# A change to a kernel

A Trainium2 kernel in raw Bass. Each change is traced through the code before it is run; then its result is given, and at the end why.

## The inputs

From the reference program:

~~~python
D_MODEL = 1024
BATCH = 1
SEQ = 1024
DEPTH = 1
DEC_BATCH = 8
DEC_SEQ = 1
PAST_LEN = 8192
PAGE_SIZE = 128
N_META = 16
MIX_WIDTH = D_MODEL
CONV_CH = MIX_WIDTH // 2
CONV_WIDTH = 3
RET_HEADS = 4
QK_DIM = (MIX_WIDTH // 2) // RET_HEADS
V_DIM = (MIX_WIDTH // 2) // RET_HEADS
RET_WIDTH = RET_HEADS * V_DIM
CHUNK = 128
D_FF = 4 * D_MODEL
ROPE_BASE = 10000.0
EPS = 1e-6
IN_WIDTHS = (CONV_CH, CONV_CH, CONV_CH, RET_HEADS * QK_DIM, RET_HEADS * QK_DIM, RET_WIDTH, RET_WIDTH)
IN_TOTAL = sum(IN_WIDTHS)
SPLITS = tuple(int(s) for s in np.cumsum(IN_WIDTHS)[:-1])
kernel_name = "hymba_conv_retention_decode_step"
_drawn_inputs = setup_inputs
def setup_inputs(seed: int = 0) -> dict:
    key = jax.random.key(seed)
    ks = jax.random.split(key, 16)
    f32 = jnp.float32
    return {
        "x_prompt": jax.random.normal(ks[0], (BATCH, SEQ, D_MODEL), f32),
        "x_sample": jax.random.normal(ks[1], (DEC_BATCH, DEC_SEQ, D_MODEL), f32),
        "cache_conv": jax.random.normal(ks[2], (DEPTH, DEC_BATCH, CONV_WIDTH - 1, CONV_CH), f32),
        "state_ret": 0.5 * jax.random.normal(ks[3], (DEPTH, DEC_BATCH, RET_HEADS, QK_DIM, V_DIM), f32),
        "meta_tokens": jax.random.normal(ks[4], (N_META, D_MODEL), f32),
        "norm_mix": 1.0 + 0.02 * jax.random.normal(ks[5], (DEPTH, D_MODEL), f32),
        "w_in": jax.random.normal(ks[6], (DEPTH, D_MODEL, IN_TOTAL), f32) * D_MODEL ** -0.5,
        "conv_w": jax.random.normal(ks[7], (DEPTH, CONV_WIDTH, CONV_CH), f32) * CONV_WIDTH ** -0.5,
        "w_out": jax.random.normal(ks[8], (DEPTH, MIX_WIDTH, D_MODEL), f32) * MIX_WIDTH ** -0.5,
        "norm_mlp": 1.0 + 0.02 * jax.random.normal(ks[9], (DEPTH, D_MODEL), f32),
        "w_up": jax.random.normal(ks[10], (DEPTH, D_MODEL, D_FF), f32) * D_MODEL ** -0.5,
        "w_down": jax.random.normal(ks[11], (DEPTH, D_FF, D_MODEL), f32) * D_FF ** -0.5,
        "norm_final": 1.0 + 0.02 * jax.random.normal(ks[12], (D_MODEL,), f32),
    }
def setup_inputs(seed=0):
    import zlib
    import numpy as np
    out = dict(_drawn_inputs(seed))
    spreads = {}
    factors = {'norm_mlp': 3.573, 'norm_final': 2.859}
    for name, (base, spread) in spreads.items():
        noise = np.random.default_rng([zlib.crc32(name.encode()), seed]).standard_normal(out[name].shape)
        drawn = base * np.exp(spread * noise) if base else spread * noise
        out[name] = __import__('jax').numpy.asarray(drawn.astype(out[name].dtype))
    for name, factor in factors.items():
        out[name] = (out[name] * factor).astype(out[name].dtype)
    return out
~~~

## The kernel

This version passes the check below. Parts that the changes do not touch are left out, as marked.

~~~python
from contextlib import ExitStack
import concourse.bass as bass
import numpy as np
from concourse import mybir
from concourse.alu_op_type import AluOpType as ALU
F32 = mybir.dt.float32
F32R = mybir.dt.float32r
ACT = mybir.ActivationFunctionType
P = 128
D = 1024
META = 16
SEQ = 1024
# ... lines 13 to 40 left out
HALF = (COLS - META) // 2
TQ = HALF // 2
SEQ_OUT = [(n, l) for n in range(KT) for l in ((0, 1) if n < 4 else (1, 0))]
GROUPS = len(SEQ_OUT)
A_OP = ((0, 0), 1, (0, 1), 2, 0, (1, 1), 3)
BANK = (0, 1, 0, 1, 2, 1, 2)
STARTS = (True, True, False, False, True, False, False)
UNITS = DFF // P // 2
LASTU = UNITS - 1
BLOCKS = 8
DN = [(b, n, (0, 1)) for b in range(BLOCKS) for n in range(4 if b < BLOCKS - 1 else 1)] + [(BLOCKS - 1, n, (t,)) for t in range(2) for n in range(1, 4)]
ND = len(DN)
NW = 4 * BLOCKS
FINAL_AT = {(NW, 3): 0, (NW + 1, 0): 1, (NW + 1, 5): 2, (NW + 2, 3): 3}
NORM_AT = {(NW + 1, 1): 0, (NW + 1, 3): 1, (NW + 2, 1): 2, (NW + 2, 6): 3}
def dn_slot(wi):
    return wi - NW + 4 if wi >= NW - 2 else 1 if wi > 4 and wi % 2 else 0
ACC = [[(4, 1), (5, 1), (6, 1), (7, 1)], [(0, 1), (7, 0), (1, 1), (2, 1)], [(0, 0), (3, 1), (1, 0), (2, 0)], [(3, 0), (4, 0), (5, 0), (6, 0)]]
OF_STEP = (None, 1, 0, 3, 3, 2, 1)
FIRST_AT = (2, 3, 4, 6)
# ... lines 61 to 68 stand in the diff
def unit_cols(n, t):
    return wide(t) if n < 2 else wide(t, CONV0) if n < 4 else narrow(t)
def narrow(t):
# ... lines 72 to 80 stand in the diff
    return half - 15 if 15 <= half <= 15 + XT else None
def tok(i):
    return P * i, min(P * i + P, COLS)
def program(nc, io):
    ctx = ExitStack()
    with ctx:
        place = [16512]
        def at(name, shape, dt, offset):
            return nc.alloc_sbuf_tensor_at(name, [P, *shape], dt, offset=offset)
        def region(size):
            here = place[0]
            place[0] = here + -(-size // 32) * 32
            assert place[0] <= 229344, place[0]
            return here
        def sem(name):
            return ctx.enter_context(nc.semaphore(name))
        W4 = 4 * COLS
# ... lines 98 to 175 left out
        std_row = [at("std_row0", [2, TQ], F32, o2 + 12288), at("std_row1", [2, TQ], F32, O_END)]
# ... lines 177 to 181 left out
        a1 = at("a1", [4, HALF], F32, o2)
# ... lines 183 to 213 left out
        pair = [ctx.enter_context(nc.psum_tensor(f"pair{i}", [P, 2, 512], F32)) for i in range(4)]
        bank = [pair[i // 2][:, i % 2, :] for i in range(8)]
        MAIN = bank[0:3]
        O_B, SC_B, KT_B, S_B, SMP_B = bank[3:8]
        XT_B = [(bank[3], bank[4]), (bank[5], bank[6])]
        x_in = [sem(f"x_in{i}") for i in range(3)]
        raw_in = [sem(f"raw_in{i}") for i in range(4)]
        ident_in, prm_in, tab_in, rope_in = sem("ident_in"), sem("prm_in"), sem("tab_in"), sem("rope_in")
        vs_out, state_in, vbc_in, gain_in = sem("vs_out"), sem("state_in"), sem("vbc_in"), sem("gain_in")
        state_out, S_out, conv_out = sem("state_out"), sem("S_out"), sem("conv_out")
        y_stored = [sem(f"y_stored{i}") for i in range(4)]
        const_set, prm_t, prm_ready = sem("const_set"), sem("prm_t"), sem("prm_ready")
        xT_done, xhi_done, xlo_done = sem("xT_done"), sem("xhi_done"), sem("xlo_done")
        ssqx_done, stdx_done, rstdx_done, diag_done = sem("ssqx_done"), sem("stdx_done"), sem("rstdx_done"), sem("diag_done")
        rope_ready = sem("rope_ready")
        w_gained, w_high, w_ready = sem("w_gained"), sem("w_high"), sem("w_ready")
        main_done, main_read = sem("main_done"), sem("main_read")
        rot_added, q_ready, u_ready, gate_ready = sem("rot_added"), sem("q_ready"), sem("u_ready"), sem("gate_ready")
        conv_done = sem("conv_done")
        score_done, masked, ktok_ready = sem("score_done"), sem("masked"), sem("ktok_ready")
        o_done, o_read, Sinc_done, S_ready = sem("o_done"), sem("o_read"), sem("Sinc_done"), sem("S_ready")
        std_ready, o_normed, yT_done, y_ready = sem("std_ready"), sem("o_normed"), sem("yT_done"), sem("y_ready")
        ksmp_ready, state_dec, state_new = sem("ksmp_ready"), sem("state_dec"), sem("state_new")
        smp_done, smp_read, qsmp_set, qsmp_ready = sem("smp_done"), sem("smp_read"), sem("qsmp_set"), sem("qsmp_ready")
        silu_done, vtail_ready = sem("silu_done"), sem("vtail_ready")
        yhi_done, ylo_done = sem("yhi_done"), sem("ylo_done")
        ctail_done, ctailT_done, crows_ready = sem("ctail_done"), sem("ctailT_done"), sem("crows_ready")
        xs_done, h_done, hsq_done, ssq_done = sem("xs_done"), sem("h_done"), sem("hsq_done"), sem("ssq_done")
        sum_done, std2_done, r_moved, rstd2_done, r_in = sem("sum_done"), sem("std2_done"), sem("r_moved"), sem("rstd2_done"), sem("r_in")
        one_done, t1_done, t2_done, t3_done, t4_done = sem("one_done"), sem("t1_done"), sem("t2_done"), sem("t3_done"), sem("t4_done")
        op_high, op_low = [sem(f"op_high{i}") for i in range(7)], [sem(f"op_low{i}") for i in range(7)]
        h_saved = [sem(f"h_saved{n}") for n in range(KT)]
        up_in, up_sums, up_high, up_ready = [sem("up_in0"), sem("up_in1")], sem("up_sums"), sem("up_high"), sem("up_ready")
        up_done, s1_done, x_copied, up_read = sem("up_done"), sem("s1_done"), sem("x_copied"), sem("up_read")
        up_scaled, mid_set, mid_sums = sem("up_scaled"), sem("mid_set"), sem("mid_sums")
        first_saved, rest_saved = [sem(f"first_saved{i}") for i in range(2)], [sem(f"rest_saved{i}") for i in range(2)]
        c22_saved, c21_saved = [sem(f"c22_saved{i}") for i in range(2)], [sem(f"c21_saved{i}") for i in range(2)]
        dn_in, dn_sums, dn_high, dn_ready = [sem("dn_in0"), sem("dn_in1")], sem("dn_sums"), sem("dn_high"), sem("dn_ready")
        dn_done, dn_read = sem("dn_done"), sem("dn_read")
        mid_in, mid_high, mid_ready = [sem(f"mid_in{j}") for j in range(7)], sem("mid_high"), sem("mid_ready")
        h_back, closed, gathered = [sem(f"h_back{i}") for i in range(4)], sem("closed"), sem("gathered")
        fT_done, fsq_done, fstd_done, frstd_done, f_ready = (sem(n) for n in (
            "fT_done", "fsq_done", "fstd_done", "frstd_done", "f_ready"))
        dve_own, passed = sem("dve_own"), sem("passed")
        def stores(passes, parity):
            return 16 * ((passes + 1 - parity) // 2)
        def wait_alone(engine, semaphore, value):
            engine.wait_ge(semaphore, value)
            engine.sem_inc(passed, 1)
        w_in_t = io["w_in"][0].rearrange("(k p) n -> p k n", p=P)
        w_out_t = io["w_out"][0].rearrange("(k p) n -> p k n", p=P)
        w_up_t = io["w_up"][0].rearrange("(k p) n -> p k n", p=P)
        w_down_t = io["w_down"][0].rearrange("(k p) n -> p k n", p=P)
        xp, xs, meta = io["x_prompt"][0], io["x_sample"], io["meta_tokens"]
        IN_TILES = [K0, Q0, U0, C0, G0, B0]
        K_ORDER = [k for k in range(KT) if k != HEADS - 1] + [HEADS - 1]
        def raw_loaded_in(h, n):
            return 16 * (2 + n // 3) + 32 * h
        def half_bank(i):
            return bank[BANK[i]]
        def out_pair(gi):
            return pair[gi % 3 if gi < 12 else 3 if gi == 12 else (gi - 1) % 3]
        def final_bank(i):
            return pair[(3, 2, 3, 2, 3, 2, 1, 0, 3)[i]]
# ... lines 278 to 284 left out
        def _(sp):
            def load_x(i):
# ... lines 287 to 293 left out
                elif i == XT - 1:
# ... lines 295 to 375 left out
            def load_mid(m):
# ... lines 377 to 384 left out
                if b == 0:
                    sp.wait_ge(up_done, 7 * LASTU + j // 2 + 1)
                elif b == 1:
                    sp.wait_ge(up_done, 7 * UNITS)
                else:
                    sp.wait_ge(dn_done, 28 * (b - 1))
                sp.dma_start(m_raw[b % 2][j][:, :, :], m_dram[2 * b:2 * b + 2, :, j, :].rearrange("u p c -> p u c")).then_inc(mid_in[j], 16)
            def load_h(n, i):
                which = (1, 0, 3, 2)[i]
                f, l = n + 4 * (which // 2), which % 2
                if n:
                    sp.wait_ge(dn_read, 7 * (n - 1) + FIRST_AT[i])
# ... lines 397 to 399 left out
            for q in range(LASTU):
# ... lines 401 to 406 left out
                if q == LASTU - 1:
                    sp.wait_ge(up_ready, 7 * LASTU)
# ... lines 409 to 413 left out
            store_row(LASTU, 0)
# ... lines 415 to 418 left out
            store_row(LASTU, 6)
            store_row(LASTU, 2)
# ... lines 421 to 426 left out
            for wi in range(NW):
                b, n = wi // 4, wi % 4
                if wi + 2 < NW:
# ... lines 430 to 434 left out
                if b < BLOCKS - 1:
                    for j in ((2,), (3, 4), (5, 6), ())[n] if b == 0 else ((0, 1, 2), (3, 4), (5, 6), ())[n]:
                        load_mid(7 * (b + 1) + j)
                if wi == 1:
                    store_sums(LASTU)
            sp.wait_ge(dn_done, 7 * (NW - 4))
# ... lines 441 to 458 left out
        def _(pool):
# ... lines 460 to 474 left out
            def head(h, last):
                for n in range(INUNITS):
                    if n + 2 < INUNITS:
                        gain((n + 2) % 3, raw_loaded_in(h, n + 2), GMIX)
                    elif not last:
                        gain((n + 2) % 3, raw_loaded_in(h + 1, n + 2 - INUNITS), GMIX)
                    if n < 2:
                        for t in range(NT):
                            pool.wait_ge(main_read, G_HEAD * h + (G_IN + NT * n + t + 1))
                            a0, a1 = wide(t)
                            s = (NT * n + t) % 2
                            dst = (k_rot, q_rot)[n]
                            g.tensor_tensor(dst[:, a0:a1], rot1[:, s, 0:a1 - a0], rot2[:, s, 0:a1 - a0], ALU.add).then_inc(rot_added, 1)
# ... lines 488 to 496 left out
                    if n == 2:
                        for t in range(NT):
                            pool.wait_ge(main_read, G_HEAD * h + (G_IN + NT * n + t + 1))
                            a0, a1 = unit_cols(n, t)
                            g.tensor_tensor(u_n[:, a0:a1], u_n[:, a0:a1], rstd_b[:, a0:a1], ALU.mult).then_inc(u_ready, 1)
# ... lines 502 to 510 left out
            def up_sum(u, i):
# ... lines 512 to 526 left out
                elif i == 1:
                    pool.wait_ge(up_sums, 4 * u + 1)
                    g.tensor_tensor(sums[1][:, :], sums[0][:, :], a11, ALU.subtract).then_inc(up_sums, 1)
                elif i == 2:
# ... lines 531 to 562 left out
            def down_low(wi, i):
                n = dn_slot(wi)
                src = dn_raw[wi % 2][:, 2 * A_OP[i][0] + A_OP[i][1], :, :] if i in (0, 2, 5) else dn_s[A_OP[i]][:, :, :]
                pool.wait_ge(dn_high, 7 * wi + i + 1)
                g.tensor_tensor(dn_lo[n][i][:, :, :], src, dn_hi[n][i][:, :, :], ALU.subtract).then_inc(dn_ready, 1)
            for wi in range(NW):
# ... lines 569 to 571 left out
            def close(q):
                b, n, ts = DN[q]
                c0, c1 = TQ * ts[0], TQ * (ts[-1] + 1)
                for which, seen in ((2, 1), (1, 2), (3, 5)):
                    pool.wait_ge(dn_read, 7 * q + (seen if q >= NW else 7))
                    c = acc(n, which)[:, c0:c1]
                    g.tensor_tensor(c, c, a1[:, n, c0:c1], ALU.add).then_inc(closed, 1)
# ... lines 579 to 582 left out
            for q in range(NW - 4, ND):
                close(q)
                if q == NW:
                    pool.wait_ge(closed, 3)
                    gather(0)
                if q >= NW:
                    pool.wait_ge(dn_read, 7 * q + 7)
                    pool.wait_ge(closed, 3 * (q - NW + 5))
                    gather(DN[q][1])
        @block.scalar
        def _(act):
            s = nc.scalar
            def high(slot, dst_slot, used, dst=w_hi):
                if used is not None:
                    act.wait_ge(main_done, used)
                s.activation(dst[:, dst_slot, :], w_raw[:, slot, :], ACT.Copy).then_inc(w_high, 1)
            act.sem_inc(state_out, 16)
            act.sem_inc(S_out, 16)
            def x_high(i):
                c0, c1 = tok(i)
                for hf in range(2):
                    act.wait_ge(xT_done, 2 * i + hf + 1)
                    src = XT_B[i % 2][hf][:, :].rearrange("p (k c) -> p k c", c=P)[:, :, 0:c1 - c0]
                    s.activation(x_hi[:, 4 * hf:4 * hf + 4, c0:c1], src, ACT.Copy).then_inc(xhi_done, 1)
            for i in range(XT):
# ... lines 608 to 610 left out
                if i == 0:
                    act.wait_ge(prm_t, 1)
                    s.activation(prm[:, :], SMP_B[:, 0:PROWS], ACT.Copy).then_inc(prm_ready, 1)
                    act.wait_ge(prm_ready, 1)
                    for u in range(U_IN):
                        act.wait_ge(raw_in[u], 16)
                        for k in (2 * u, 2 * u + 1):
                            ins = s.activation(wv_hi[:, k, :], unit(u, 2)[:, k % 2, :], ACT.Copy, scale=prm[:, GMIX + k:GMIX + k + 1])
# ... lines 619 to 630 left out
            def retention(h, step):
                if step:
# ... lines 633 to 635 left out
                    s.activation(o_tok[0:rows, c, :], O_B[0:rows, 0:P], ACT.Copy)
                    s.activation(O_B[0:rows, P:2 * P], O_B[0:rows, 0:P], ACT.Square, accum_out=ms_o[0:rows, c:c + 1]).then_inc(o_read, 1)
                    act.wait_ge(o_read, 9 * h + c + 1)
                if step < XT:
# ... lines 640 to 643 left out
                    s.activation(k_tok[0:rows, c % 2, :], KT_B[0:rows, 0:P], ACT.Copy,
                                 scale=hsc[0:rows, bass.ds(h, 1), kd:kd + 1].rearrange("p a b -> p (a b)")).then_inc(ktok_ready, 1)
            def y_high(parts, l):
                c0, c1 = cols(l)
                for k0, k1 in parts:
                    ins = s.activation(y_hi[:, k0:k1, l, :], y_raw[:, k0:k1, c0:c1], ACT.Copy)
                ins.then_inc(yhi_done, 1)
            def head(h, last):
                for n in range(INUNITS):
# ... lines 653 to 657 left out
                    for t in range(NT):
# ... lines 659 to 661 left out
                        if j == 4:
                            act.wait_ge(rot_added, 6 * h + 3)
                            s.activation(k_smp, k_rot[:, PROMPT:COLS], ACT.Copy, scale=SCALE).then_inc(ksmp_ready, 1)
                            s.activation(v_tail[0:TAIL, :].unsqueeze(1), v[0:TAIL, XT - 1:XT, bass.ds(h * P, P)], ACT.Copy).then_inc(vtail_ready, 1)
                        if j == 5:
                            wait_alone(act, state_in, 16 * h + 16)
                            s.activation(state[:, :, :], state[:, :, :], ACT.Copy,
                                         scale=hsc[:, bass.ds(h, 1), GAM:GAM + 1].rearrange("p a b -> p (a b)")).then_inc(state_dec, 1)
                        if j == 6:
                            act.wait_ge(rot_added, 6 * h + 6)
                            act.wait_ge(qsmp_set, 1)
                            s.activation(q_smp[:, :, :].rearrange("p a b -> p (a b)")[:, 0:SAMPLES * SAMPLES:SAMPLES + 1],
                                         q_rot[:, PROMPT:COLS], ACT.Copy).then_inc(qsmp_ready, 1)
# ... lines 675 to 679 left out
                        if j == 12:
                            act.wait_ge(smp_done, h + 1)
                            s.activation(o_smp[0:SAMPLES, :], SMP_B[0:SAMPLES, 0:P], ACT.Copy)
# ... lines 683 to 689 left out
                        if n == 4:
                            a0, a1 = narrow(t)
                            wait_alone(act, main_read, G_HEAD * h + (G_IN + j + 1))
                            yg = y_raw[:, bass.ds(4 + h, 1), a0:a1]
# ... lines 694 to 707 left out
            s.activation(c_rows[0:2 + SAMPLES, :], SMP_B[0:2 + SAMPLES, :], ACT.Copy).then_inc(crows_ready, 1)
# ... lines 709 to 719 left out
            def first_block(k):
                if k:
                    act.wait_ge(t1_done, k)
                s.activation(b_one[:, :], hid_half(k, 0), ACT.Copy, scale=gain_at(k)).then_inc(one_done, 1)
            def op_split(i, k):
# ... lines 725 to 731 left out
                src = hid_half(n, 1 if i in (1, 4, 6) else 0)
                if i in (1, 4):
                    s.activation(b_hi[i][:, k, :], src, ACT.Copy).then_inc(op_high[i], 1)
                else:
                    s.activation(b_hi[i][:, k, :], src, ACT.Copy, scale=gain_at(n)).then_inc(op_high[i], 1)
            def block_split(i):
# ... lines 738 to 740 left out
                s.activation(b_hi[i][:, :, :], hid[:, n0:n0 + 4, META:META + HALF], ACT.Copy).then_inc(op_high[i], 1)
            def std_rows(t):
# ... lines 743 to 745 left out
                s.activation(std_row[t][0:1, :, :], pair[3][0:1, :, 0:TQ], ACT.Sqrt, scale=1.0 / D, bias=eps[0:1, :]).then_inc(std2_done, 1)
# ... lines 747 to 751 left out
            def up_split(u, i):
# ... lines 753 to 760 left out
                s.activation(up_hi[i][:, :, :], up_source(u, i), ACT.Copy).then_inc(up_high, 1)
# ... lines 762 to 778 left out
            def down_split(wi, i):
                n = dn_slot(wi)
                if wi == 0:
                    act.wait_ge(up_done, 7 * LASTU + i // 2 + 1)
                elif wi < 5:
                    act.wait_ge(dn_done, 7 * (wi - 1) + i + 1)
                elif wi == 5:
                    act.wait_ge(dn_read, 7 * 4)
                elif n < 2:
                    act.wait_ge(dn_done, 7 * (wi - 2) + i + 1)
                else:
                    act.wait_ge(dn_done, 7 * (NW - 4))
                if i in (0, 2, 5):
                    act.wait_ge(dn_in[wi % 2], 64 * (wi // 2 + 1))
                    src = dn_raw[wi % 2][:, 2 * A_OP[i][0] + A_OP[i][1], :, :]
                else:
                    act.wait_ge(dn_sums, 4 * wi + A_OP[i] + 1)
                    src = dn_s[A_OP[i]][:, :, :]
                s.activation(dn_hi[n][i][:, :, :], src, ACT.Copy).then_inc(dn_high, 1)
            def mid_split(m):
                b, j = m // 7, m % 7
                act.wait_ge(mid_in[j], 16 * (b + 1))
                s.activation(m_hi[b % 2][j][:, :, :], m_raw[b % 2][j][:, :, :], ACT.Copy).then_inc(mid_high, 1)
            def squared(q, which):
                act.wait_ge(up_scaled, 4 * q + which + 1)
                x = (hid_half(0, 0), hid_half(6, 0), hid_half(2, 0), hid_half(3, 1))[which]
# ... lines 805 to 811 stand in the diff
                        if q > 1:
                            squared(q - 1, 3)
                        if q:
                            act.wait_ge(up_read, 5 * q - 1)
                        else:
                            act.wait_ge(t4_done, 1)
                        act.wait_ge(up_done, 7 * q + 1)
                        s.activation(hid_half(0, 1).rearrange("p (t c) -> p t c", c=TQ), pair[0][:, :, 0:TQ], ACT.Copy).then_inc(s1_done, 1)
                        if q == 1:
                            squared(0, 2)
                            squared(0, 3)
                    if q == 0 and i < 2:
                        std_rows(i)
                    if q == 0 and i == 2:
                        act.wait_ge(up_done, 3)
                        act.wait_ge(op_low[3], 1)
                        s.activation(hid_half(0, 0).rearrange("p (t c) -> p t c", c=TQ), pair[0][:, :, 0:TQ], ACT.Copy).then_inc(x_copied, 1)
                    if q and i == 2:
                        squared(q, 0)
                    if q < LASTU:
                        for u, j in SPLITS.get((q, i), ((q + 1, i),)):
                            up_split(u, j)
                    else:
                        if i:
                            mid_split(i - 1)
# ... lines 837 to 843 stand in the diff
                        block_split(3 + 2 * i)
                    if q == 0 and i == 2:
                        for k in range(4):
# ... lines 847 to 865 stand in the diff
                s.activation(sq_f[0:rows, :, :], final_bank(i)[0:rows, :, :], ACT.Square, accum_out=ssq_f[0:rows, i % 2:i % 2 + 1]).then_inc(fsq_done, 1)
                act.wait_ge(fsq_done, i + 1)
                if i >= 2:
                    act.wait_ge(frstd_done, i - 1)
                s.activation(std_f[0:rows, i % 2:i % 2 + 1], ssq_f[0:rows, i % 2:i % 2 + 1], ACT.Sqrt, scale=1.0 / D, bias=eps[0:rows, :]).then_inc(fstd_done, 1)
        @block.vector
        def _(dve):
            d = nc.vector
            def low(slot, dst_slot, high_count, lo=w_lo, hi=w_hi):
                dve.wait_ge(w_high, high_count)
                d.tensor_tensor(lo[:, dst_slot, :], w_raw[:, slot, :], hi[:, dst_slot, :], ALU.subtract).then_inc(w_ready, 1)
            dve.sem_inc(y_ready, 3)
            d.memset(eps, EPS).then_inc(const_set, 1)
            d.memset(ones[:, :], 1.0).then_inc(const_set, 1)
            def read_v(i):
                rows = tok(i)[1] - tok(i)[0]
                gi = max(2 * i - 1, 0)
# ... lines 883 to 896 left out
            def x_low(i):
                c0, c1 = tok(i)
                for hf in range(2):
                    dve.wait_ge(xhi_done, 2 * i + hf + 1)
                    src = XT_B[i % 2][hf][:, :].rearrange("p (k c) -> p k c", c=P)[:, :, 0:c1 - c0]
                    d.tensor_tensor(x_lo[:, 4 * hf:4 * hf + 4, c0:c1], src, x_hi[:, 4 * hf:4 * hf + 4, c0:c1], ALU.subtract).then_inc(xlo_done, 1)
# ... lines 903 to 951 left out
            def head(h, last):
# ... lines 953 to 958 left out
                for n in range(INUNITS):
                    for t in range(NT):
# ... lines 961 to 964 left out
                        a0, a1 = unit_cols(n, t)
                        w = a1 - a0
# ... lines 967 to 987 left out
                        if n < 2:
# ... lines 989 to 991 left out
                            d.tensor_tensor(rot1[:, sl, 0:w], pb[:, 0:w], cosr[:, a0:a1], ALU.mult)
                            d.tensor_tensor(rot2[0:64, sl, 0:w], pb[64:128, 0:w], sinr[64:128, a0:a1], ALU.mult)
                            d.tensor_tensor(rot2[64:128, sl, 0:w], pb[0:64, 0:w], sinr[0:64, a0:a1], ALU.mult).then_inc(main_read, 1)
                        elif n == 2:
                            d.tensor_tensor(u_n[:, a0:a1], pb[:, 0:w], rstd_b[:, a0:a1], ALU.mult).then_inc(main_read, 1)
                        elif n == 3:
                            dve.wait_ge(u_ready, 3 * h + t + 1)
                            d.tensor_tensor(cu[:, a0:a1], pb[:, 0:w], u_n[:, a0:a1], ALU.mult).then_inc(main_read, 1)
                        elif n == 4:
                            d.tensor_tensor(y_raw[:, bass.ds(4 + h, 1), a0:a1], pb[:, 0:TW].unsqueeze(1), rstd_b[:, a0:a1].unsqueeze(1), ALU.mult).then_inc(main_read, 1)
                        else:
                            if t == 0:
                                dve.wait_ge(gate_ready, h + 1)
                            yb = y_raw[:, bass.ds(h, 1), a0:a1]
# ... lines 1006 to 1042 left out
            def halves(x):
                return x.rearrange("p (t c) -> p t c", c=TQ)
            def out_read(gi):
# ... lines 1046 to 1049 left out
                d.tensor_tensor(hc, out_pair(gi)[:, :, 0:TQ], hc, ALU.add).then_inc(h_done, 1)
# ... lines 1051 to 1056 left out
            def combine(j, k):
# ... lines 1058 to 1063 left out
                elif j == 2:
# ... lines 1065 to 1068 left out
                elif j == 3:
# ... lines 1070 to 1078 left out
            def op_rest(i, k):
                n = k + 4 if i in (2, 6) else k
                dve.wait_ge(op_high[i], k + 1)
                src = hid_half(n, 1 if i in (1, 4, 6) else 0)
                if i in (1, 4):
                    if i == 4:
                        dve.wait_ge(conv_out, 48)
                    d.tensor_tensor(b_lo[i][:, k, :], src, b_hi[i][:, k, :], ALU.subtract).then_inc(op_low[i], 1)
                else:
                    d.scalar_tensor_tensor(out=b_lo[i][:, k, :], in0=src, scalar=gain_at(n), in1=b_hi[i][:, k, :], op0=ALU.mult, op1=ALU.subtract).then_inc(op_low[i], 1)
# ... lines 1089 to 1092 left out
            def up_low(u, i):
                dve.wait_ge(up_high, 7 * u + i + 1)
                if i in (0, 2, 5):
                    r, c = A_OP[i]
                    src = up_raw[u % 2][:, r, 4 * c:4 * c + 4, :]
                else:
                    src = (up_s if u else up_s0)[A_OP[i]][:, :].rearrange("p (k n) -> p k n", n=P)
                d.tensor_tensor(up_lo[i][:, :, :], src, up_hi[i][:, :, :], ALU.subtract).then_inc(up_ready, 1)
# ... lines 1101 to 1126 left out
            def mid_low(m, half):
                b, j = m // 7, m % 7
                dve.wait_ge(mid_high, m + 1)
                d.tensor_tensor(m_lo[b % 2][j][:, half, :], m_raw[b % 2][j][:, half, :], m_hi[b % 2][j][:, half, :], ALU.subtract).then_inc(mid_ready, 1)
            def split(x):
                return x.rearrange("p (t c) -> p t c", c=TQ)
# ... lines 1133 to 1135 left out
            def scaled(q, which):
                x = (b11, b22, b21, b12)[which]
                src = pair[0][:, :, 0:TQ] if q and which == 0 else x
# ... lines 1139 to 1142 left out
                        dve.wait_ge(x_copied, 1)
                    dve.wait_ge(r_in, 16)
                d.scalar_tensor_tensor(out=x, in0=src, scalar=0.0, in1=r_cols[which % 2], op0=ALU.max, op1=ALU.mult).then_inc(up_scaled, 1)
            def mid_sum(q, i):
                c11, t2, c21, t3, t1, t4, c22 = (hid_half(j, 0) for j in range(7))
                c12 = hid_half(3, 1)
                if i == 0:
                    dve.wait_ge(mid_set, 4 * q + 4)
                    if q:
                        dve.wait_ge(rest_saved[(q - 1) % 2], 32 * ((q - 1) // 2 + 1))
                    d.tensor_tensor(t1, c12, c11, ALU.subtract).then_inc(mid_sums, 1)
                elif i == 1:
                    dve.wait_ge(mid_sums, 4 * q + 1)
                    d.tensor_tensor(t2, c22, t1, ALU.subtract).then_inc(mid_sums, 1)
                elif i == 2:
                    d.tensor_tensor(t3, c22, c12, ALU.subtract).then_inc(mid_sums, 1)
                else:
# ... lines 1160 to 1166 stand in the diff
                    if i == 0 and q > 1:
                        for j in range(4):
                            mid_sum(q - 1, j)
                    if i == 1:
                        dve.wait_ge(up_done, 7 * q + 2)
                        dve.wait_ge(s1_done, q + 1)
                        d.tensor_tensor(u2, yb, s1, ALU.add).then_inc(up_read, 1)
                    if i == 2 and q:
                        dve.wait_ge(up_done, 7 * q + 3)
                        dve.wait_ge(first_saved[(q - 1) % 2], 16 * ((q - 1) // 2 + 1))
                        scaled(q, 0)
                    if i == 3:
                        dve.wait_ge(up_done, 7 * q + 4)
                        d.tensor_tensor(u3, yb, s1, ALU.add).then_inc(up_read, 1)
                    if i == 4:
                        dve.wait_ge(up_done, 7 * q + 5)
                        dve.wait_ge(up_read, 5 * q + 2)
                        if q:
                            dve.wait_ge(c22_saved[(q - 1) % 2], 16 * ((q - 1) // 2 + 1))
                        else:
                            dve.wait_ge(op_low[5], 1)
                        d.tensor_tensor(b22, zb, u3, ALU.add).then_inc(up_read, 1)
                    if i == 5:
                        dve.wait_ge(up_done, 7 * q + 6)
                        if q:
                            dve.wait_ge(c21_saved[(q - 1) % 2], 16 * ((q - 1) // 2 + 1))
                        d.tensor_tensor(b21, yb, s1, ALU.add).then_inc(up_read, 1)
                    if i == 6:
                        dve.wait_ge(up_done, 7 * q + 7)
                        d.tensor_tensor(b12, zb, u2, ALU.add).then_inc(up_read, 1)
                    if q == 0 and i == 1:
                        block_rest(3)
# ... lines 1199 to 1211 stand in the diff
                        for k in range(4):
                            op_rest(6, k)
                        dve.wait_ge(r_moved, 48)
                        d.reciprocal(std_col[0:86, :], std_col[0:86, :]).then_inc(rstd2_done, 1)
                    if q and i >= 4 and (q, i) != (LASTU, 6):
                        scaled(q, i - 3)
                    if q == 0 and i == 5:
                        scaled(0, 0)
                        scaled(0, 1)
                    if q == 0 and i == 6:
                        scaled(0, 2)
                        scaled(0, 3)
            def split(x):
                return x.rearrange("p (t c) -> p t c", c=TQ)
            def final_norm(i):
                rows = final_rows(i)
                dve.wait_ge(fstd_done, i + 1)
# ... lines 1229 to 1237 left out
            for q, (b, n, ts) in enumerate(DN):
                c0, c1 = TQ * ts[0], TQ * (ts[-1] + 1)
                for i in range(7):
                    src = half_bank(i)[:, 0:TQ].unsqueeze(1) if len(ts) == 1 else pair[BANK[i]][:, :, 0:TQ]
                    dve.wait_ge(dn_done, 7 * q + i + 1)
                    if (b, n) == (0, 2):
                        if i == 1:
                            dve.wait_ge(mid_sums, 4 * UNITS)
                        if i == 2:
                            dve.wait_ge(first_saved[LASTU % 2], stores(UNITS, LASTU % 2))
                        if i == 3:
                            dve.wait_ge(c21_saved[LASTU % 2], stores(UNITS, LASTU % 2))
                        if i == 5:
                            dve.wait_ge(rest_saved[LASTU % 2], 2 * stores(UNITS, LASTU % 2))
                            dve.wait_ge(c22_saved[LASTU % 2], stores(UNITS, LASTU % 2))
                    if i == 0:
                        to = split(a1[:, n, c0:c1])
# ... lines 1255 to 1261 stand in the diff
                        d.tensor_tensor(to, src, split(h_in[:, k, :]), ALU.add).then_inc(dn_read, 1)
                    else:
                        if i == 4:
                            dve.wait_ge(dn_read, 7 * q + 4)
# ... lines 1266 to 1282 stand in the diff
                final_norm(i)
        @block.tensor
        def _(pe):
            m_ = nc.tensor
            def three(out, pairs, waits=None, middle=None):
                for i, (sh, sl, mh, ml) in enumerate(pairs):
                    if waits and i in waits:
                        pe.wait_ge(*waits[i])
                    m_.matmul(out, sh, mh, start=i == 0, stop=False)
                    m_.matmul(out, sh, ml, start=False, stop=False)
                    ins = m_.matmul(out, sl, mh, start=False, stop=i == len(pairs) - 1)
                    if middle and i == len(pairs) // 2 - 1:
                        middle()
                return ins
            def transposes(i):
                c0, c1 = tok(i)
                rows = c1 - c0
                pe.wait_ge(x_in[i % 3], 16 * (i // 3 + 1) + 16 * (i % 3 == 0) + 16 * (i == XT - 1))
# ... lines 1301 to 1347 left out
            def w_pairs(slot, src_hi, src_lo, a0, a1, order=range(KT), width=P, n0=0, hi=w_hi, lo=w_lo):
                return [(hi[:, slot, width * k + n0:width * k + n0 + P], lo[:, slot, width * k + n0:width * k + n0 + P],
                         src_hi[:, k, a0:a1], src_lo[:, k, a0:a1]) for k in order]
# ... lines 1351 to 1378 left out
            def head(h, last):
                for n in range(INUNITS):
                    pe.wait_ge(w_ready, INUNITS * h + (U_IN + n + 1))
                    for t in range(NT):
                        j = NT * n + t
                        a0, a1 = unit_cols(n, t)
# ... lines 1385 to 1389 left out
                        three(MAIN[t][:, 0:a1 - a0], w_pairs(n % 2, x_hi, x_lo, a0, a1), middle=middle).then_inc(main_done, 1)
# ... lines 1391 to 1416 left out
            def out_group(gi):
# ... lines 1418 to 1430 left out
                for t in range(2):
                    for idx, k in enumerate(K_ORDER):
# ... lines 1433 to 1435 left out
                        mh, ml = y_hi[:, k, l, TQ * t:TQ * t + TQ], y_lo[:, k, c0 + TQ * t:c0 + TQ * t + TQ]
                        to = out_pair(gi)[:, t, 0:TQ]
                        m_.matmul(to, sh, mh, start=idx == 0, stop=False)
                        m_.matmul(to, sh, ml, start=False, stop=False)
                        ins = m_.matmul(to, sl, mh, start=False, stop=idx == KT - 1)
                ins.then_inc(main_done, 1)
            def row_sums(t):
# ... lines 1443 to 1446 left out
                for l in range(2):
                    ins = m_.matmul(pair[3][:, l, 0:TQ], ones[:, :], ssq_h[:, l, TQ * t:TQ * t + TQ], start=True, stop=True)
# ... lines 1449 to 1451 left out
            def product(to, shs, sls, mhs, mls, i):
                last = len(mhs) - 1
                more = not STARTS[i]
                for k in range(len(mhs)):
                    m_.matmul(to, shs[k], mhs[k], start=STARTS[i] and k == 0, stop=False, skip_group_check=more)
                    m_.matmul(to, shs[k], mls[k], start=False, stop=False, skip_group_check=more)
                    ins = m_.matmul(to, sls[k], mhs[k], start=False, stop=k == last, skip_group_check=more)
                return ins
            for q in range(UNITS):
                for i in range(7):
                    pe.wait_ge(up_ready, 7 * q + i + 1)
                    if i == 0:
                        if q == 0:
                            pe.wait_ge(h_done, GROUPS - 2)
                        elif q == 1:
# ... lines 1467 to 1469 left out
                    elif i == 2:
                        pe.wait_ge(s1_done, q + 1)
                    elif i in (1, 4) and q:
                        pe.wait_ge(up_read, 5 * q - (1 if i == 1 else 0))
                    elif i == 3:
                        pe.wait_ge(up_read, 5 * q + 1)
                    elif i >= 5:
# ... lines 1477 to 1483 left out
                    for t in range(2):
                        ins = product(pair[BANK[i]][:, t, 0:TQ], [up_hi[i][:, k, :] for k in range(4)], [up_lo[i][:, k, :] for k in range(4)],
                                      [b_hi[i][:, k, TQ * t:TQ * t + TQ] for k in range(4)], [b_lo[i][:, k, TQ * t:TQ * t + TQ] for k in range(4)], i)
# ... lines 1487 to 1489 left out
            def final_transposes(i):
                l, c0, c1 = FINAL[i]
                pe.wait_ge(closed, 12 if i < 4 else 21)
                if i == 4:
                    pe.wait_ge(dn_read, 7 * ND)
                if i in (2, 3, 4, 5):
                    pe.wait_ge(f_ready, i - 1)
                elif i == 8:
                    pe.wait_ge(f_ready, 5)
                if i == REST:
                    pe.wait_ge(gathered, 16)
                for f in range(KT):
                    src = rest_f[:, f, :] if l is None else acc(f % 4, 2 * (f // 4) + l)[:, c0:c1]
                    ins = m_.transpose(final_bank(i)[0:final_rows(i), f // 4, P * (f % 4):P * (f % 4) + P], src, ident[:, :])
                ins.then_inc(fT_done, 1)
            for q, (b, n, ts) in enumerate(DN):
                wi = q if q < NW else q - 3
                for i in range(7):
                    pe.wait_ge(dn_ready, 7 * wi + i + 1)
                    pe.wait_ge(mid_ready, 14 * b + 2 * i + 2)
                    if i == 0:
                        if q:
                            pe.wait_ge(dn_read, 7 * q - 4)
                        else:
                            pe.wait_ge(up_scaled, 4 * LASTU + 1)
                    elif i in (1, 4):
                        if q:
                            pe.wait_ge(dn_read, 7 * q - (1 if i == 1 else 0))
                        else:
                            pe.wait_ge(up_read, 5 * UNITS - (1 if i == 1 else 0))
                    elif i < 4:
                        pe.wait_ge(dn_read, 7 * q + i - 1)
                    else:
                        pe.wait_ge(dn_read, 7 * q + i - 1)
                    wn = dn_slot(wi)
                    for t in ts:
                        ins = product(half_bank(i)[:, 0:TQ] if len(ts) == 1 else pair[BANK[i]][:, t, 0:TQ], [dn_hi[wn][i][:, k, :] for k in range(2)], [dn_lo[wn][i][:, k, :] for k in range(2)],
                                      [m_hi[b % 2][i][:, k, TQ * t:TQ * t + TQ] for k in range(2)], [m_lo[b % 2][i][:, k, TQ * t:TQ * t + TQ] for k in range(2)], i)
                    ins.then_inc(dn_done, 1)
                    if (q, i) in FINAL_AT:
                        final_transposes(FINAL_AT[(q, i)])
            for i in range(4, len(FINAL)):
                final_transposes(i)
def tables():
    f = np.float32
    inv = (f(1) / np.power(f(10000), np.arange(0, DK, 2, dtype=f) / f(DK))).astype(f)
    pos = np.concatenate([np.arange(PROMPT, dtype=f), np.full(SAMPLES, PAST, f)])
    ang = (pos[None, :] * inv[:, None]).astype(f)
    cos, sin = np.cos(ang).astype(f), np.sin(ang).astype(f)
    gamma = np.exp(np.log(f(1) - f(2) ** (f(-5) - np.arange(HEADS, dtype=f))).astype(f)).astype(np.float64)
    i = np.arange(P)
    mask_t = np.zeros((P, HEADS, P))
# ... lines 1542 to 1586 left out
~~~

## The check

Each version is built for the chip and then run in the instruction-level simulator with its race detector on. The run must end, and the outputs must be finite and agree with the reference within bounds. A version can fail by a data race, a semaphore race, a deadlock, NaN or inf, wrong values, a read of memory that it has not written, or a refusal by the build. The simulator fills memory that was never written with NaN and refuses most reads of bytes that still belong to an earlier tile. The race detector takes semaphore waits and drains, with what follows from them, as order. Queue order serves between TensorE's matmuls and transposes, except in the row-tile case below; on another engine it does not order a compute instruction's write after an earlier compute instruction's read, whatever the distance. It also counts as data races, when nothing orders them, two engines on one PSUM bank and 32-partition quadrant, reads included; two matmuls from different row tiles of one tiling mode into one bank and quadrant; and two Pool instructions in which different Q7 cores both read or both write the same 16 partitions, the cores being counted from each operand's start partition. A wait on an engine's compute instruction covers its earlier compute instructions. Most reads of SBUF or PSUM bytes last written under another tensor's name are refused, padding included.

## Change 1, to the kernel above

~~~diff
--- before.py
+++ after.py
@@ -61,8 +61,10 @@
 def cols(half):
     c0 = META + HALF * half
     return c0, c0 + HALF
-def mid_step(n):
-    return {0: {4: 0}, 1: {1: 1, 4: 2}, 2: {1: 3, 4: 4}, 3: {1: 5, 4: 6}}[n]
+def mid_step(b, n):
+    if b == 0:
+        return ({}, {4: 0}, {0: 1, 2: 2, 4: 3}, {0: 4, 2: 5, 4: 6})[n]
+    return ({4: 0}, {1: 1, 4: 2}, {1: 3, 4: 4}, {1: 5, 4: 6})[n]
 def wide(t, first=0):
     return (first, START[0] + TW) if t == 0 else (START[t], START[t] + TW)
 CONV0 = META - 2
@@ -72,9 +74,9 @@
     return START[t], START[t] + TW
 WARM = (7, 12)
 AHEAD = {}
-for _wi in range(5, 10):
+for _wi in range(5, NW):
     for _i in range(7):
-        AHEAD.setdefault(min(28 + (28 * (_wi - 5) + 4 * _i) // 5 + 1, 55), []).append((_wi, _i))
+        AHEAD.setdefault(max(30 + 62 * (_wi - 5) // 10 + 55 * _i // 100, 7 * (_wi - 2) + _i), []).append((_wi, _i))
 FINAL = [(l, c, c + P) for l in range(2) for c in (0, P)] + [(0, 256, 384), (None, 496, HALF), (0, 384, 496), (1, 256, 384), (1, 384, 496)]
 REST = 5
 def chunk_step(half):
@@ -805,7 +807,8 @@
                 s.activation(x, x, ACT.Square).then_inc(mid_set, 1)
             up_split(0, 2)
             SPLITS = {(0, 0): ((0, 3),), (0, 1): ((0, 4),), (0, 2): ((0, 5),), (0, 3): ((0, 6),), (0, 4): ((1, 0),), (0, 5): ((1, 1), (1, 2), (1, 3)),
-                      (0, 6): (), (1, 0): ((1, 4), (1, 5)), (1, 1): ((1, 6), (2, 0)), (1, 2): ((2, 1),), (1, 3): ((2, 2),), (1, 4): ((2, 3), (2, 4))}
+                      (0, 6): ((1, 4), (1, 5), (1, 6)), (1, 0): (), (1, 1): ((2, 0),), (1, 2): (), (1, 3): (), (1, 4): ((2, 1), (2, 2)), (1, 5): ((2, 3), (2, 4)),
+                      (1, 6): ((2, 5), (2, 6))}
             for q in range(UNITS):
                 for i in range(7):
                     if i == 0:
@@ -837,7 +840,7 @@
                         down_split(0, i)
                     if q and i in (4, 5):
                         squared(q, i - 3)
-                    if q == 0 and i == 5:
+                    if q == 0 and i == 6:
                         squared(0, 0)
                         squared(0, 1)
                     if q == 0 and i < 2:
@@ -847,19 +850,20 @@
                             op_split(6, k)
             for q, (b, n, ts) in enumerate(DN):
                 for i in range(7):
-                    if b < BLOCKS - 1 and i in mid_step(n):
-                        mid_split(7 * (b + 1) + mid_step(n)[i])
+                    if b < BLOCKS - 1 and i in mid_step(b, n):
+                        mid_split(7 * (b + 1) + mid_step(b, n)[i])
+                    if q == 0 and i == 0:
+                        mid_split(6)
+                    if b == 0 and i == 0:
+                        act.wait_ge(dn_done, 7 * q + 1)
+                        s.activation(a1[:, n, :].rearrange("p (t c) -> p t c", c=TQ), pair[BANK[0]][:, :, 0:TQ], ACT.Copy).then_inc(dn_read, 1)
                     if q < 4:
                         down_split(q + 1, i)
-                    elif q < 8:
+                    else:
                         for wi, j in AHEAD.get(7 * q + i, ()):
                             down_split(wi, j)
-                    elif q + 2 < NW:
-                        down_split(q + 2, i)
-                    if q == 0 and i == 3:
+                    if q == 0 and i == 5:
                         squared(LASTU, 3)
-                    if q == 0 and i == 0:
-                        mid_split(6)
             for i in range(len(FINAL)):
                 rows = final_rows(i)
                 act.wait_ge(fT_done, i + 1)
@@ -1160,7 +1164,8 @@
                     dve.wait_ge(mid_sums, 4 * q + 2)
                     d.tensor_tensor(t4, c21, t2, ALU.subtract).then_inc(mid_sums, 1)
             LOWS = {(0, 0): (), (0, 1): ((0, 4),), (0, 2): (), (0, 3): (), (0, 4): ((0, 6),), (0, 5): ((1, 0), (1, 1)), (0, 6): ((1, 2), (1, 3)),
-                    (1, 0): ((1, 4), (1, 5)), (1, 1): ((1, 6), (2, 0)), (1, 2): ((2, 1),), (1, 3): ((2, 2),), (1, 4): ((2, 3), (2, 4))}
+                    (1, 0): (), (1, 1): ((1, 4), (1, 5)), (1, 2): ((1, 6), (2, 0)), (1, 3): (), (1, 4): ((2, 1), (2, 2)), (1, 5): ((2, 3), (2, 4)),
+                    (1, 6): ((2, 5), (2, 6))}
             for q in range(UNITS):
                 yb, zb = pair[1][:, :, 0:TQ], pair[2][:, :, 0:TQ]
                 for i in range(7):
@@ -1199,13 +1204,13 @@
                     if q == 0 and i == 2:
                         block_rest(5)
                         up_low(0, 5)
-                    if q == 1 and i < 3:
-                        for j in ((0, 1), (2,), (3,))[i]:
-                            mid_sum(0, j)
                     if q < LASTU:
                         for u, j in LOWS.get((q, i), ((q + 1, i),)):
                             up_low(u, j)
-                    elif i >= 2:
+                    if q == 1 and i in (1, 2):
+                        mid_sum(0, 2 * i - 2)
+                        mid_sum(0, 2 * i - 1)
+                    if q == LASTU and i >= 2:
                         mid_low(i - 2, 0)
                         mid_low(i - 2, 1)
                     if q == 0 and i == 3:
@@ -1255,7 +1260,7 @@
                     else:
                         to = split(acc(n, OF_STEP[i])[:, c0:c1])
                     if i == 0 and b == 0:
-                        d.tensor_copy(to, src).then_inc(dn_read, 1)
+                        dve.wait_ge(dn_read, 7 * q + 1)
                     elif b == 0 and i in (1, 2, 3, 5):
                         k = (1, 2, 3, 5).index(i)
                         dve.wait_ge(h_back[k], 16 * n + 16)
@@ -1266,17 +1271,16 @@
                         if q >= NW and i >= 5:
                             dve.wait_ge(closed, 3 * (q - NW + 4) + i - 4)
                         d.tensor_tensor(to, src, to, ALU.add).then_inc(dn_read, 1)
-                    if q == 0 and i < 2:
-                        mid_low(5 + i, 0)
-                        mid_low(5 + i, 1)
-                    if q == 0 and i == 2:
+                    if q == 0 and i < 4:
+                        mid_low(5 + i // 2, i % 2)
+                    if q == 0 and i == 4:
                         scaled(LASTU, 3)
                     if q == 1 and i < 4:
                         mid_sum(LASTU, i)
                     if b < BLOCKS - 1:
                         for back in (1, 2):
-                            if i - back in mid_step(n):
-                                mid_low(7 * (b + 1) + mid_step(n)[i - back], back - 1)
+                            if i - back in mid_step(b, n):
+                                mid_low(7 * (b + 1) + mid_step(b, n)[i - back], back - 1)
                     if (q, i) in NORM_AT:
                         final_norm(NORM_AT[(q, i)])
             for i in range(4, len(FINAL)):
~~~

### Trace

1. The diff, in order.
   - `mid_step(b, n)`: a separate schedule for block 0, and for later blocks the i=4, 1/4 pattern with n=0 at 4. It moves `mid_split`/`mid_low` (`m_hi`, `m_lo`, `mid_high`, `mid_ready`).
   - `AHEAD`: now covers wi 5 to 31 with new step keys (`dn_hi`, `dn_high`).
   - `SPLITS`: ACT's `up_split` for units 1 and 2 is moved (`up_hi`, `up_high`).
   - `squared(0, 0)` and `squared(0, 1)` move from i=5 to i=6 (`mid_set`).
   - ACT down loop: `mid_split(6)` moves before `down_split`. ACT copies bank pair 0 into `a1[:, n, :]` for block 0 and increments `dn_read`. `squared(LASTU, 3)` moves to i=5.
   - `LOWS`: DVE's `up_low` for units 1 and 2 is moved (`up_lo`, `up_ready`).
   - `mid_sum(0, j)` moves to i=1 and i=2, after the lows.
   - DVE down loop: the block-0 `tensor_copy` becomes `dve.wait_ge(dn_read, 7 * q + 1)`. `mid_low(5/6)` is spread over i=0..3, `scaled(LASTU, 3)` goes to i=4, and calls become `mid_step(b, n)`.

2. `mid_step`, block 0. The values per n are {}, {4:0}, {0:1,2:2,4:3} and {0:4,2:5,4:6}, seven splits in order 0..6. DVE runs `mid_low` at i-1 and i-2. For n=2, i=1 gives (8,0), i=2 gives (8,1), i=3 and 4 give unit 9, and i=5 and 6 give unit 10. `mid_ready` is therefore still incremented in order, and all 14 halves come before q=4.

3. `AHEAD`. For wi=5 the key is max(30+55*i//100, 21+i), so 30..33. For wi=6 it is 36..39. For wi=15 the keys end at 97 and wi=16 starts at 98. For wi=31 the keys are 203..209. The order is ascending, so `dn_high` counts keep their meaning. Does a split wait on a product that needs it? wi=16, i=0 at step 98 waits `dn_done` 7*14+1 = 99, which needs PE pass 14, whose weights were split by step 90. wi=5 waits `dn_read` 28, all reads of passes 0..3, before pass 5 needs it. No cycle.

4. `SPLITS`. ACT order is (1,0); (1,1),(1,2),(1,3); (1,4),(1,5),(1,6); (2,0); (2,1),(2,2); (2,3),(2,4); (2,5),(2,6); then the default (3,i). Each occurs once, in order. The slot waits inside `up_split` are left out.

5. `squared(0, 0)` needs `up_scaled` 1, which DVE gives at (0,5). Squares 2 and 3 follow at q=1, i=0, after ACT's s1 copy, so `mid_set` reaches 4 in the same order. Nothing on DVE before `scaled(0, 3)` needs `mid_set`.

6. `LOWS`. DVE makes (1,4),(1,5) at q=1, i=1, behind `up_done` 9. PE's product (1,1) needs `up_ready` 9, given at (0,5), so it does not wait on them. (1,6) comes at i=2, behind `up_done` 10, which needs (1,2) only. No cycle here either.

7. `mid_sum(0, ...)`. Does `scaled(1, 0)` at i=2 overwrite `c11` while `mid_sum(0, 0)` reads it? `mid_sum(0, 1)` at i=1 waits `mid_sums` 1, which is that reader's completion. `mid_sum(0, 2)` now runs after `scaled(1, 0)`, but it reads `c22` and `c12`, not `c11`. The later write of b22 at i=4 waits `up_read` 5q+2 = 7, the i=3 instruction, which covers the mid sums before it.

8. The ACT copy. PSUM source and SBUF destination are legal for ScalarE. At q=0 it waits `dn_done` 1; PE's i=2 product into the same bank waits `dn_read` 1, so bank pair 0 is safe. DVE waits `dn_read` 1 before i=1. Earlier owners of the bytes under `a1` are partly left out; no verdict rests on them.

9. Who now increments `dn_read`? In block 0, ACT does for i=0 and DVE for i=1..6. Can ACT's increment for pass q+1 come before DVE's last ones for pass q? Take q=0 and q=1. PE's product (1,0) waits `dn_read` 7*1-4 = 3, plus weights and `mid_ready` 2. PE's (0,6) waits `dn_read` 5. So after (1,0), `dn_done` is 8 with only five reads guaranteed: ACT's i=0 and DVE's i=1..4.

10. What holds ACT back? In its q=0 trip, `down_split(1, i)` waits `dn_done` up to 7 and `dn_in`. `squared(LASTU, 3)` at i=5 waits `up_scaled` 4*15+4 = 64, given by DVE's `scaled(LASTU, 3)` after its i=4. At q=1, i=0, `mid_step(0, 1)` has no key 0, and the copy waits only `dn_done` 8. None of these waits comes from DVE's i=5 or i=6 read.

11. DVE's i=5 read also waits on a DMA, `h_back[3]` 16, which ACT does not. With the count at 5, either DVE's i=5 or ACT's copy of pass 1 may give the sixth increment. PE's (1,1) waits `dn_read` 7*1-1 = 6, meant as DVE's i=5 read of bank pair 1 (`BANK[5]` = 1, `BANK[1]` = 1). If ACT supplies the sixth, PE starts writing pair 1 while DVE may still read it.

12. Does another wait of (1,1) close that? `dn_ready` 9 comes from Pool after ACT's `down_split(1, 1)`, in trip q=0. `mid_ready` 4 is long past. Neither follows DVE's i=5. SP's `load_h` has the same fault: for n=1, i=3 it waits `dn_read` 0+6, meant to follow the i=5 read of `h_in`.

13. Was the count sound before? Every `dn_read` increment came from DVE in queue order, each read's completion adding one, so 6 could only mean the i=5 read. The moved copy breaks that.

14. The rest of the DVE hunk. `mid_low(5, 0)` to `(6, 1)` now end at i=3, and PE's (0,6) needs `mid_ready` 14, so that wait is met after DVE's i=3. `scaled(LASTU, 3)` after i=4 feeds ACT at i=5; DVE's i=4 needs PE (0,4), whose weights were split at LASTU. No deadlock. DVE's own wait on 7q+1 is sound, since it needs all seven of the earlier pass plus ACT's.

15. Weighing. The one fault found is `dn_read` shared by two engines with no order between DVE's increments 6 and 7 and ACT's 8. The wait for 6 on PE, and that on SP, can be met by different increments. The bank-1 overlap (a data race) follows from it, so the first report should be a semaphore race on `dn_read` at the start of pass 1. Simulated timing may favour DVE, but a detector that looks at order should still see it.

Verdict before the run: it fails with a semaphore race (chance of passing: 8 in 100).

### Result

The version failed with a semaphore race.

~~~text
SemaphoreRace: Activation (I-3677) increments semaphore 230:dn_read from 7 to 8 and is not ordered after SP (I-728)'s wait for it >= 6, which can be met by DVE (I-6081) (incremented it to 6) and also by this update: on hardware the wait may pass after either.
~~~

## Trying a fix

Step 9, with steps 10 to 13, found this. Activation's 7 to 8 is its `a1` copy at q=1; SP's wait for 6 is `load_h(1, 3)`, met by DVE's read at (0,5). The copy's block needs an order after the earlier pass's seven increments; PE's waits have the same fault.

~~~diff
--- before.py
+++ after.py
@@ -856,4 +856,6 @@
                         mid_split(6)
                     if b == 0 and i == 0:
+                        if q:
+                            act.wait_ge(dn_read, 7 * q)
                         act.wait_ge(dn_done, 7 * q + 1)
                         s.activation(a1[:, n, :].rearrange("p (t c) -> p t c", c=TQ), pair[BANK[0]][:, :, 0:TQ], ACT.Copy).then_inc(dn_read, 1)
~~~

ACT's increment to 7q+1 now follows all 7q earlier ones, and DVE's next follows its own wait for 7q+1, so both handovers of `dn_read` are ordered and the waits of SP and PE regain their meaning. The new risk is a cycle: ACT at pass q waits for DVE's pass q-1, whose printed needs ACT met in earlier trips. Left-out SP waits, and data races that the report hid, remain the main doubt. Chance of passing: 86 in 100.

The patched version passed the check.

The run confirms that the wait for `7 * q` on ACT orders `dn_read` for the check, and that it closes no cycle in the simulated build; the patched version was not run on a chip. The patch cures the fault and keeps the whole change. It gives up one overlap: ACT's copy for a later block-0 pass, with the splits behind it, can no longer run beside DVE's last reads of the pass before. No other printed place needs mending. That `load_h(1, 3)` is the waiting call rests on a call site left out.

## Why change 1 failed

The rule that decides the case is the check's on semaphore waits: an increment that a wait did not count is safe when it is ordered after the wait, or after the increments that the wait counted. ACT's had neither order. Before the change, `d.tensor_copy(to, src).then_inc(dn_read, 1)` kept every increment on DVE's queue.

A chip could be harmed (not run): the reload of `h_in` could pass the read. PE's (1,1), also waiting for 6, could write bank pair 1 under DVE's read, which the Trainium skill's page "PSUM — Partial Sum Buffer" says raises `PSUM_COLLISION` and returns wrong data.

The trace in hindsight. The forecast before the run of change 1 was right. Steps 9 to 12 decided it, and they hold. The message names SP's wait, which step 12 gave as the second case; PE's came first, in step 11.

The bank-pair-1 overlap of step 11 has the same cause. In the patched version ACT's increment for a pass follows all seven of the pass before, so PE's wait for 6 again means DVE's i=5 read. Steps 4 and 8 left slot waits and the earlier owners of `a1` unseen. The patched version keeps both moves and passes, which settles those doubts for the check.

To carry over. When one instruction in a counted sequence moves to another engine but keeps incrementing the shared semaphore, check each wait on that semaphore for whether the other engine's next increment could meet it first.
